# A change to a kernel

A Trainium2 kernel in Tile. Each change is traced through the code before it is run; then its result is given, and at the end why.

## The reference

~~~python
import jax, jax.numpy as jnp
from jax import lax
import numpy as np
D_MODEL = 2048
BATCH = 1
SEQ = 256
DEPTH = 2
CHUNK = 64
MIX_A = D_MODEL
MIX_B = D_MODEL
MIX = MIX_A + MIX_B
H_A = 8
DV_A = MIX_A // H_A
DK_A = DV_A // 2
QK_A = H_A * DK_A
H_B = 8
DB = MIX_B // H_B
CONV_W = 4
LRU_C = 8.0
EPS = 1e-6
SEG_SIZES = [2 * QK_A, MIX_A, MIX_A, MIX_A, H_A, H_A, MIX_B, MIX_B]
SPLIT_AT = [int(s) for s in np.cumsum(SEG_SIZES)[:-1]]
N_IN = int(sum(SEG_SIZES))
kernel_name = "hymba_style_mlstm_rglru_trunk"
def rms_norm(x, g):
    x32 = x.astype(jnp.float32)
    y = x32 * lax.rsqrt(jnp.mean(x32 * x32, axis=-1, keepdims=True) + EPS)
    return (y * g.astype(jnp.float32)).astype(x.dtype)
def causal_dwconv(x, w):
    c = x.shape[-1]
    return lax.conv_general_dilated(
        x, w[:, None, :].astype(x.dtype), window_strides=(1,), padding=[(CONV_W - 1, 0)],
        dimension_numbers=("NWC", "WIO", "NWC"), feature_group_count=c)
def mlstm_chunkwise(q, k, v, i_pre, log_f):
    b_, s_, h_, dk = q.shape
    dv = v.shape[-1]
    nc = s_ // CHUNK
    def chunks(t):
        return t.reshape(b_, nc, CHUNK, h_, t.shape[-1]).transpose(1, 0, 3, 2, 4)
    def gchunks(t):
        return t.reshape(b_, nc, CHUNK, h_).transpose(1, 0, 3, 2)
    causal = jnp.tril(jnp.ones((CHUNK, CHUNK), dtype=bool))
    def step(carry, xs):
        c_st, n_st, m_st = carry
        qc, kc, vc, ic, fc = xs
        bcum = jnp.cumsum(fc, axis=-1)
        dmat = jnp.where(causal, bcum[..., :, None] - bcum[..., None, :] + ic[..., None, :], -jnp.inf)
        inter = bcum + m_st[..., None]
        m_t = jnp.maximum(inter, jnp.max(dmat, axis=-1))
        w_inter = jnp.exp(inter - m_t)
        sc = jnp.einsum("bhtk,bhsk->bhts", qc, kc) * jnp.exp(dmat - m_t[..., None])
        num = jnp.einsum("bhts,bhsv->bhtv", sc, vc) + w_inter[..., None] * jnp.einsum("bhtk,bhkv->bhtv", qc, c_st)
        den = jnp.sum(sc, axis=-1) + w_inter * jnp.einsum("bhtk,bhk->bht", qc, n_st)
        hc = num / jnp.maximum(jnp.abs(den), jnp.exp(-m_t))[..., None]
        b_last = bcum[..., -1]
        g = b_last[..., None] - bcum + ic
        m_new = jnp.maximum(b_last + m_st, jnp.max(g, axis=-1))
        decay = jnp.exp(b_last + m_st - m_new)
        wk = jnp.exp(g - m_new[..., None])
        c_new = decay[..., None, None] * c_st + jnp.einsum("bhs,bhsk,bhsv->bhkv", wk, kc, vc)
        n_new = decay[..., None] * n_st + jnp.einsum("bhs,bhsk->bhk", wk, kc)
        return (c_new, n_new, m_new), hc
    init = (jnp.zeros((b_, h_, dk, dv), jnp.float32),
            jnp.zeros((b_, h_, dk), jnp.float32),
            jnp.zeros((b_, h_), jnp.float32))
    _, hs = lax.scan(step, init, (chunks(q), chunks(k), chunks(v), gchunks(i_pre), gchunks(log_f)))
    return hs.transpose(1, 0, 3, 2, 4).reshape(b_, s_, h_, dv)
def rg_lru(x, w_a, b_a, w_x, b_x, lam):
    b_, s_, _ = x.shape
    xh = x.reshape(b_, s_, H_B, DB)
    r = jax.nn.sigmoid(jnp.einsum("bshi,hij->bshj", xh, w_a.astype(jnp.float32)).reshape(b_, s_, MIX_B)
                       + b_a.astype(jnp.float32))
    i = jax.nn.sigmoid(jnp.einsum("bshi,hij->bshj", xh, w_x.astype(jnp.float32)).reshape(b_, s_, MIX_B)
                       + b_x.astype(jnp.float32))
    log_a = -LRU_C * r * jax.nn.softplus(-lam.astype(jnp.float32))
    a = jnp.exp(log_a)
    u = x * i * jnp.sqrt(-jnp.expm1(2.0 * log_a))
    def combine(left, right):
        a1, h1 = left
        a2, h2 = right
        return a1 * a2, a2 * h1 + h2
    _, h = lax.associative_scan(combine, (a, u), axis=1)
    return h
def hybrid_layer(x, norm_g, w_in, i_bias, f_bias, qk_conv, head_norm_g,
                 lru_conv_w, lru_conv_b, w_a, b_a, w_x, b_x, lam, w_out):
    b_, s_, _ = x.shape
    f32 = jnp.float32
    u = rms_norm(x, norm_g)
    p = u @ w_in
    qk, v, o, z_a, ig, fg, xb, z_b = jnp.split(p, SPLIT_AT, axis=-1)
    qk = jax.nn.silu(causal_dwconv(qk, qk_conv))
    q, k = jnp.split(qk, 2, axis=-1)
    q = q.reshape(b_, s_, H_A, DK_A).astype(f32)
    k = k.reshape(b_, s_, H_A, DK_A).astype(f32) * (DK_A ** -0.5)
    v = v.reshape(b_, s_, H_A, DV_A).astype(f32)
    i_pre = ig.astype(f32) + i_bias.astype(f32)
    log_f = jax.nn.log_sigmoid(fg.astype(f32) + f_bias.astype(f32))
    h = mlstm_chunkwise(q, k, v, i_pre, log_f)
    h = h * jax.nn.sigmoid(o.astype(f32)).reshape(b_, s_, H_A, DV_A)
    mu = jnp.mean(h, axis=-1, keepdims=True)
    var = jnp.mean(jnp.square(h - mu), axis=-1, keepdims=True)
    h = ((h - mu) * lax.rsqrt(var + EPS)).reshape(b_, s_, MIX_A) * head_norm_g.astype(f32)
    y_a = h.astype(x.dtype) * jax.nn.silu(z_a)
    xc = causal_dwconv(xb, lru_conv_w) + lru_conv_b
    y_b = rg_lru(xc.astype(f32), w_a, b_a, w_x, b_x, lam).astype(x.dtype) * jax.nn.silu(z_b)
    return x + jnp.concatenate([y_a, y_b], axis=-1) @ w_out
def setup_inputs(seed: int = 0) -> dict:
    key = jax.random.key(seed)
    ks = jax.random.split(key, 20)
    f32 = jnp.float32
    n = lambda k, shp: jax.random.normal(k, shp, f32)
    u_lam = jax.random.uniform(ks[13], (DEPTH, MIX_B), f32, 0.9, 0.999)
    s_lam = u_lam ** (1.0 / LRU_C)
    return {
        "x": n(ks[0], (BATCH, SEQ, D_MODEL)),
        "norm_g": 1.0 + 0.02 * n(ks[1], (DEPTH, D_MODEL)),
        "w_in": n(ks[2], (DEPTH, D_MODEL, N_IN)) * (D_MODEL ** -0.5),
        "i_bias": 0.1 * n(ks[3], (DEPTH, H_A)),
        "f_bias": jnp.linspace(3.0, 6.0, H_A, dtype=f32)[None, :] + 0.1 * n(ks[4], (DEPTH, H_A)),
        "qk_conv": n(ks[5], (DEPTH, CONV_W, 2 * QK_A)) * (CONV_W ** -0.5),
        "head_norm_g": 1.0 + 0.02 * n(ks[6], (DEPTH, MIX_A)),
        "lru_conv_w": n(ks[7], (DEPTH, CONV_W, MIX_B)) * (CONV_W ** -0.5),
        "lru_conv_b": 0.02 * n(ks[8], (DEPTH, MIX_B)),
        "w_a": n(ks[9], (DEPTH, H_B, DB, DB)) * (DB ** -0.5),
        "b_a": 0.02 * n(ks[10], (DEPTH, MIX_B)),
        "w_x": n(ks[11], (DEPTH, H_B, DB, DB)) * (DB ** -0.5),
        "b_x": 0.02 * n(ks[12], (DEPTH, MIX_B)),
        "lam": jnp.log(s_lam) - jnp.log1p(-s_lam),
        "w_out": n(ks[14], (DEPTH, MIX, D_MODEL)) * (MIX ** -0.5),
        "final_g": 1.0 + 0.02 * n(ks[15], (D_MODEL,)),
    }
def reference(x, norm_g, w_in, i_bias, f_bias, qk_conv, head_norm_g,
              lru_conv_w, lru_conv_b, w_a, b_a, w_x, b_x, lam, w_out, final_g):
    for l in range(DEPTH):
        x = hybrid_layer(x, norm_g[l], w_in[l], i_bias[l], f_bias[l], qk_conv[l], head_norm_g[l],
                         lru_conv_w[l], lru_conv_b[l], w_a[l], b_a[l], w_x[l], b_x[l], lam[l], w_out[l])
    return rms_norm(x, final_g)
_drawn_inputs = setup_inputs
def setup_inputs(seed=0):
    import zlib
    import numpy as np
    out = dict(_drawn_inputs(seed))
    spreads = {}
    factors = {'i_bias': 27.637, 'head_norm_g': 4.782, 'b_a': 64.0, 'b_x': 39.946, 'final_g': 7.561}
    for name, (base, spread) in spreads.items():
        noise = np.random.default_rng([zlib.crc32(name.encode()), seed]).standard_normal(out[name].shape)
        drawn = base * np.exp(spread * noise) if base else spread * noise
        out[name] = __import__('jax').numpy.asarray(drawn.astype(out[name].dtype))
    for name, factor in factors.items():
        out[name] = (out[name] * factor).astype(out[name].dtype)
    return out
~~~

## The kernel

This version passes the check below. Parts that the changes do not touch are left out, as marked.

~~~python
from collections import deque
from contextlib import ExitStack
import concourse.bass as bass
import concourse.tile as tile
from concourse import mybir
from concourse._compat import with_exitstack
F32 = mybir.dt.float32
F32R = mybir.dt.float32r
AF = mybir.ActivationFunctionType
ALU = mybir.AluOpType
AX = mybir.AxisListType
PSUM = bass.MemoryType.PSUM
P = 128
D = 2048
T = 256
KT = D // P
DEPTH = 2
NH = 8
NG = 4
EPS = 1e-6
DK_SCALE = 128.0 ** -0.5
C_QK, C_V, C_O, C_Z, C_XB, C_ZB = 0, 2048, 4096, 6144, 8208, 10256
O_NG, O_HG, O_QKW, O_LW, O_LB, O_BA, O_BX, O_LAM, NPAR = 0, 16, 32, 96, 160, 176, 192, 208, 224
AHEAD = 3
LANDING = 4
BORDER = 7
def _nunits(item):
    return {"in": 4, "out": 2, "gate": 1, "last": 8}[item[0]]
def _sequence():
    def units(item):
        return [(item, j) for j in range(_nunits(item))]
# ... lines 32 to 50 left out
def _plan():
    return list(dict.fromkeys(item for item, _ in _sequence()))
def _blocks():
    at, n = {}, 0
    for item in _plan():
        for j in range(_nunits(item)):
            at[item, j] = n
            n += 1
    return at
def _by_channel(l, kind, g):
    return (kind, g) == ("zb", NG - 1)
@with_exitstack
def tile_trunk(ctx, tc, x, xt, par, gw, gb, ws, final_g, out):
    nc = tc.nc
    V, S, G, PE = nc.vector, nc.scalar, nc.gpsimd, nc.tensor
    const = ctx.enter_context(tc.tile_pool(name="const", bufs=1))
    wraw = ctx.enter_context(tc.tile_pool(name="wraw", bufs=3))
    wsp = ctx.enter_context(tc.tile_pool(name="wsp", bufs=4))
    act = ctx.enter_context(tc.tile_pool(name="act", bufs=1))
    work = ctx.enter_context(tc.tile_pool(name="work", bufs=1))
    small = ctx.enter_context(tc.tile_pool(name="small", bufs=2))
    dram = ctx.enter_context(tc.tile_pool(name="dram", bufs=1, space=bass.MemoryType.DRAM))
    psum = ctx.enter_context(tc.tile_pool(name="psum", bufs=1, space=PSUM))
    st = {"nload": 0, "credit": 0.0, "nprep": 0, "pair": 0, "aux": 0}
    def aux(name):
        st["aux"] = 1 - st["aux"]
        return psum.tile([P, 512], F32, tag=f"aux{st['aux']}", name=name, bufs=2)
    def new_acc():
        st["pair"] = 1 - st["pair"]
        return psum.tile([P, 2, 512], F32, tag=f"acc{st['pair']}", name="acc")
    warm = const.tile([P, 1], F32, name="warm")
    V.memset(warm, 0.0)
    S.copy(out=warm, in_=warm)
    xd = [dram.tile([P, 2, 512], F32, name=f"x_d{c}") for c in range(4)]
    def new_x_acc():
        st["xa"] = act.tile([P, 2, D], F32, tag="xacc", name="x_acc")
    def load_x_acc():
        new_x_acc()
        for c in range(4):
            nc.sync.dma_start(out=st["xa"][:, :, 512 * c : 512 * c + 512], in_=xd[c])
    def store_x(c):
        S.dma_start(out=xd[c], in_=st["xa"][:, :, 512 * c : 512 * c + 512])
# ... lines 93 to 96 left out
    pars = const.tile([P, DEPTH, NPAR], F32, name="pars")
    S.dma_start(out=pars[:, 0, 0:16], in_=par[:, 0:16])
    S.dma_start(out=pars[:, 0, 16:NPAR], in_=par[:, 16:NPAR])
    S.dma_start(out=pars[:, 1, :], in_=par[:, NPAR : 2 * NPAR])
    XTAGS = ("sA", "sC", "sD", "sE")
    def load_xt(c, b):
        if b == 0:
            xT_parts.append(work.tile([P, 4, T], F32, tag=XTAGS[c], name=f"xp{c}"))
        k = 4 * c + 2 * b
        nc.sync.dma_start(out=xT_parts[c][:, 2 * b : 2 * b + 2, :], in_=xtv[:, k : k + 2, :])
    def load_x(c):
        if c == 0:
            nc.sync.dma_start(out=gbs, in_=gb.rearrange("h (l c) -> h l c", l=DEPTH))
            for l in range(DEPTH):
                nc.sync.dma_start(out=gwr[l], in_=gw[l])
            new_ss()
        cs = slice(512 * c, 512 * c + 512)
        nc.sync.dma_start(out=st["xa"][:, :, cs], in_=xv[:, :, cs])
    def use_x(c):
        square_sum(c)
        store_x(c)
        if c == 3:
            st["x_in"] = True
    gbs = const.tile([NH, DEPTH, 2], F32, name="gbs")
    gwr = [small.tile([P, KT, 16], F32, tag="gwr", name=f"gwr{l}") for l in range(DEPTH)]
    ones = const.tile([NH, 1], F32, name="ones")
    G.memset(ones, 1.0)
    epst = const.tile([P, 1], F32, name="epst")
    G.memset(epst, EPS)
    def tt_(o, a, b, op):
        return V.tensor_tensor(out=o, in0=a, in1=b, op=op)
    def stt(o, a, s, b, op0, op1):
        return V.scalar_tensor_tensor(out=o, in0=a, scalar=s, in1=b, op0=op0, op1=op1)
    def ts_(o, a, s1, op0, s2=None, op1=None):
        if s2 is None:
            return V.tensor_scalar(out=o, in0=a, scalar1=s1, scalar2=None, op0=op0)
        return V.tensor_scalar(out=o, in0=a, scalar1=s1, scalar2=s2, op0=op0, op1=op1)
    def log1p_exp_half(x_, tl):
        z = tl("z")
        stt(z, x_, -1.0, x_, ALU.mult, ALU.min)
        S.activation(out=z, in_=z, func=AF.Exp)
        d = tl("d")
        ts_(d, z, 2.0, ALU.add)
        V.reciprocal(out=d, in_=d)
        s = tl("s")
        tt_(s, z, d, ALU.mult)
        s2 = z
        tt_(s2, s, s, ALU.mult)
        p = d
        ts_(p, s2, 1.0 / 15, ALU.mult)
        for c in (13, 11, 9, 7, 5, 3):
            stt(p, p, 1.0 / c, s2, ALU.add, ALU.mult)
        stt(p, p, 1.0, s, ALU.add, ALU.mult)
        return p
    sp4 = const.tile([P, DEPTH, 16], F32, name="sp4")
    sp8 = const.tile([P, DEPTH, 16], F32, name="sp8")
    lam = pars[:, :, O_LAM : O_LAM + 16]
    def tl_lam(nm):
        return small.tile([P, DEPTH, 16], F32, tag=f"lam_{nm}", name=f"lam_{nm}", bufs=1)
    def lam_gen():
        ql = log1p_exp_half(lam, tl_lam)
        nl = tl_lam("n")
        ts_(nl, lam, -4.0, ALU.mult, 0.0, ALU.max)
        stt(sp4, ql, 8.0, nl, ALU.mult, ALU.add)
        ts_(sp8, sp4, -2.0, ALU.mult)
        yield 1.5
    def order(ins, prev):
        tc.add_manual_dep(ins.ins, prev.ins.name,
                          mybir.DependencyInfo(mybir.DependencyClass.NoSync, mybir.DependencyReason.DATA),
                          reason="an order of the program")
    def here(ins, after="wL"):
        order(ins, st[after])
    bg = deque()
    timed = []
    def pump(budget):
        st["credit"] = min(st["credit"] + budget, budget)
        i = 0
        while i < len(bg) and st["credit"] > 0:
            try:
                c = next(bg[i])
            except StopIteration:
                del bg[i]
                continue
            if c is None:
                break
            if c == "wait":
                i += 1
            else:
                st["credit"] -= c
    def require(key):
        i = 0
        while key not in st:
            i = step(i)
    def step(i):
        i %= len(bg)
        try:
            return i + 1 if next(bg[i]) == "wait" else 0
        except StopIteration:
            del bg[i]
            return 0
    def drain():
        i = 0
        while bg:
            i = step(i)
    halves = []
    seq, blocks = _sequence(), _blocks()
    def load_unit(hf):
        n = st["nload"]
        st["nload"] += 1
        item, j = hf["at"]
        raw = hf["box"]["raw"] = wraw.tile([P, 2048], F32, tag="raw", name="raw")
        if n < 4:
# ... lines 209 to 223 left out
    def add_unit(mms, before=None, after=None, paired=False, own=None):
        box = {}
        halves.append([dict(box=box, i=i, mm=mms[i], split=None, paired=paired, own=own and own[i],
                            before=before if i == 0 else None, after=after if i == 1 else None) for i in range(2)])
    def prepare(hf):
# ... lines 229 to 241 left out
        if hf["own"]:
            H, L = hf["own"]()
        else:
            H = wsp.tile([P, 2, 512], F32R, tag="H", name="wH")
            L = wsp.tile([P, 2, 512], F32R, tag="L", name="wL")
        for o in ((slice(0, 1), slice(1, 2)) if n == 0 else (slice(0, 2),)):
            st["wH"] = S.copy(out=H[:, o], in_=r[:, o])
            st["wL"] = tt_(L[:, o], r[:, o], H.bitcast(F32)[:, o], ALU.subtract)
        hf["split"] = (H.rearrange("p s n -> p (s n)"), L.rearrange("p s n -> p (s n)"))
# ... lines 251 to 267 left out
    def mm_b(acc, k0, first, last):
        def f(H, L):
            Hv = H.rearrange("p (k c) -> p k c", k=4)
            Lv = L.rearrange("p (k c) -> p k c", k=4)
            ps = acc()
            xs = st["x"]
            for W, part in ((Hv, 0), (Lv, 1)):
                for k in range(4):
                    moving = xs[:, k0 + k].rearrange("p a t -> p (a t)") if part == 0 else xs[:, k0 + k, 0, :]
                    for ct in range(2):
                        PE.matmul(ps[:, ct, T * part : 2 * T], W[:, k, P * ct : P * ct + P], moving,
                                  start=first and k == 0 and part == 0, stop=last and k == 3 and part == 1,
                                  skip_group_check=True)
        return f
    def chunk_in(l, kind, g, postfn, beforefn=None):
        def make_acc():
            box = {}
            def acc():
                if "t" not in box:
                    box["t"] = new_acc()
                return box["t"]
            return acc
# ... lines 290 to 303 left out
    def bc(ap2, n):
        return ap2.unsqueeze(1).to_broadcast([P, n, T])
    rb_d = [dram.tile([2, P], F32, name=f"rb_d{l}") for l in range(DEPTH)]
    def rms_stats(l):
        ss = st["ss"]
        ms = small.tile([P, 2], F32, tag="ms", name="ms")
        V.tensor_reduce(out=ms, in_=ss, axis=AX.X, op=ALU.add)
        rows = small.tile([P, 32], F32, tag="rstd", name="rstd")
        G.memset(rows, 0.0)
        rstd = rows[:, 0:2]
        S.activation(out=rstd, in_=ms, func=AF.Sqrt, bias=epst, scale=1.0 / D)
        V.reciprocal(out=rstd, in_=rstd)
        st["rstd", l] = rstd
        turned = small.tile([P, 32], F32, tag="rstdT", name="rstdT", bufs=1)
# ... lines 318 to 320 left out
    def rms_bcast(l):
        rb = small.tile([P, T], F32, tag="rb", name="rb", bufs=1)
        G.dma_start(out=rb, in_=rb_d[l].rearrange("t p -> (t p)").partition_broadcast(P))
        st["rb", l] = rb
    def new_ss():
        st["ss"] = small.tile([P, 2, 4], F32, tag="ss", name="ss", bufs=1)
    def square_sum(c):
        for t in range(2):
            junk = work.tile([P, 512], F32, tag="sF", name="junk")
            S.activation(out=junk, in_=st["xa"][:, t, 512 * c : 512 * c + 512], func=AF.Square,
                         accum_out=st["ss"][:, t, c : c + 1])
    def conv(x_, o, ct, wcol, l, bias):
        wv = pars[:, l, wcol : wcol + 4]
        if bias is None:
            S.activation(out=o[:, ct, :], in_=x_[:, ct, :], func=AF.Copy, scale=wv[:, 3:4])
        else:
            S.activation(out=o[:, ct, :], in_=x_[:, ct, :], func=AF.Identity, scale=wv[:, 3:4], bias=bias)
        for d in (1, 2, 3):
            stt(o[:, ct, d:T], x_[:, ct, 0 : T - d], wv[:, 3 - d : 4 - d], o[:, ct, d:T], ALU.mult, ALU.add)
    def new_tok():
        return work.tile([P, 4, 4, 2, 32], F32, tag="tok", name="tok")
    def by_block(tok, t):
        return tok[:, :, :, t, :].rearrange("p m c j -> p c m j")
    def to_channels(l, acc):
        require(("rstd", l))
        rstd = st["rstd", l]
        tok = new_tok()
        for t in range(2):
            S.activation(out=by_block(tok, t), in_=acc[:, t, :].rearrange("p (c m j) -> p c m j", c=4, m=4),
                         func=AF.Copy, scale=rstd[:, t : t + 1])
        return swapped(tok)
    def swapped(tok, blk=None):
        if blk is None:
            blk = work.tile([P, 4, 256], F32, tag="blk", name="blk")
        fr = work.tile([P, 4, 4, 2, 32], F32, tag="fr", name="fr", bufs=2)
        V.transpose(out=blk.rearrange("p m n -> p (m n)"), in_=tok.rearrange("p m c t j -> p (m c t j)"))
        moved = dram.tile([P, 4, 256], F32, tag="moved", name="moved", bufs=2)
        for a in range(4):
            nc.sync.dma_start(out=moved[:, a].rearrange("(m j) n -> j m n", m=4), in_=blk[32 * a : 32 * a + 32])
        G.dma_start(out=fr.rearrange("p a c t i -> p a (c t i)"), in_=moved)
        return fr
    def pieces(fr):
        return fr.rearrange("p a c t i -> p (c t) a i")
    def whole(t_):
        return t_.rearrange("p c (t a i) -> p (c t) a i", t=2, a=4)
    def split_channels(fr, scale, H, L):
        ch = new_tok().rearrange("p m c t j -> p m (c t j)")
        for ct in range(4):
            S.activation(out=ch[:, ct].rearrange("p (t a i) -> p t a i", t=2, a=4),
                         in_=fr[:, :, ct].rearrange("p a t i -> p t a i"), func=AF.Copy, scale=scale[:, ct : ct + 1])
        S.copy(out=H, in_=ch)
        tt_(L, ch, H.bitcast(F32), ALU.subtract)
    def joined(fr):
        ch = work.tile([P, 4, T], F32, tag="ch", name="ch")
        S.copy(out=whole(ch), in_=pieces(fr))
        return ch
    def evac_b(l, o, acc):
        require(("rb", l))
        S.copy(out=o, in_=acc[:, :, 0:T])
        tt_(o, o, acc[:, :, T : 2 * T], ALU.add)
        tt_(o, o, bc(st["rb", l], 2), ALU.mult)
        st["credit"] -= 1.2
    nG_d = [dram.tile([NH, T], F32, name=f"nG_d{l}") for l in range(DEPTH)]
    def gates(l):
        gr = gwr[l]
        st["gwp"] = []
        for i in range(2):
            gwp = act.tile([P, KT // 2, 104], F32R, tag=("yaH", "yaL")[i], name="gwp")
            G.memset(gwp.bitcast(F32), 0.0)
            kts = slice(8 * i, 8 * i + 8)
            for s in range(2):
                hs, ls = slice(32 * s, 32 * s + 8), slice(64 + 32 * s, 72 + 32 * s)
                S.copy(out=gwp[:, :, hs], in_=gr[:, kts, 8 * s : 8 * s + 8])
                tt_(gwp[:, :, ls], gr[:, kts, 8 * s : 8 * s + 8], gwp.bitcast(F32)[:, :, hs], ALU.subtract)
            st["gwp"].append(gwp)
    def gates_mm(l):
        ps = aux("ps_g")
        for kt in range(KT):
            m = PE.matmul(ps[0:104, :], st["gwp"][kt // 8][:, kt % 8, :], st["x"][:, kt].rearrange("p a t -> p (a t)"),
                          start=kt == 0, stop=kt == KT - 1)
            if kt == 0:
                order(m, st["mm"])
        st["ps_g"] = ps
    def gates_gen(l):
        ps, rb = st["ps_g"], st["rb", l]
        scs = work.tile([P, 8, T], F32, tag="xcs", name="scs")
        def sc(nm):
            return scs[0:NH, "ifzsd".index(nm), :]
        gi, x_ = sc("i"), sc("f")
        t_ = sc("z")
        here(tt_(x_, ps[32:40, T : 2 * T], rb[32:40, :], ALU.mult))
        tt_(gi, ps[32:40, 0:T], rb[32:40, :], ALU.mult)
        tt_(x_, x_, gi, ALU.add)
        tt_(t_, ps[96:104, 0:T], rb[96:104, :], ALU.mult)
        stt(x_, x_, gbs[:, l, 1:2], t_, ALU.add, ALU.add)
        t_ = sc("s")
        tt_(gi, ps[0:8, 0:T], rb[0:8, :], ALU.mult)
        for rows, half in ((slice(0, 8), slice(T, 2 * T)), (slice(64, 72), slice(0, T))):
            tt_(t_, ps[rows, half], rb[rows, :], ALU.mult)
            tt_(gi, gi, t_, ALU.add)
        yield 0.6
        q = log1p_exp_half(x_, sc)
        yield 4
        ts_(q, q, -2.0, ALU.mult)
        stt(x_, x_, 0.0, q, ALU.min, ALU.add)
        Fc = sc("z")
        V.tensor_tensor_scan(out=Fc, data0=ones.to_broadcast([NH, T]), data1=x_, initial=0.0, op0=ALU.mult, op1=ALU.add)
        sT = scs[0:64, 5, :]
        G.memset(sT, 0.0)
        stt(sT[0:8, :], gi, gbs[:, l, 0:1], Fc, ALU.add, ALU.subtract)
        Gm = sc("s")
        V.tensor_tensor_scan(out=Gm, data0=sT[0:8, :], data1=sT[0:8, :], initial=0.0, op0=ALU.max, op1=ALU.max)
        stt(sT[32:40, :], Fc, -1.0, Gm, ALU.mult, ALU.subtract)
        nG = sc("d")
        ts_(nG, Gm, -1.0, ALU.mult)
        nc.gpsimd.dma_start(out=nG_d[l], in_=nG)
        st["sT"], st["sb"] = sT, scs[0:64, 6, :]
        yield 3
    def gates_tr(l):
        sT = st["sT"]
        for _ in range(2):
            yield "wait"
        sb = st["sb"]
        V.transpose(out=sb, in_=sT)
        sv = sb.rearrange("p (t a i) -> p t a i", t=2, a=4)
        at = [small.tile([P, 2, NH], F32, tag=f"at{q_}", name=f"at{q_}", bufs=1) for q_ in range(2)]
        for q_ in range(2):
            for a in range(4):
                rows = slice(32 * a, 32 * a + 32)
                G.dma_start(out=at[q_][rows], in_=sv[32 * q_ : 32 * q_ + 32, :, a, 0:NH])
        yield 0.3
        for _ in range(LANDING + 2):
            yield "wait"
        here(S.activation(out=at[1], in_=at[1], func=AF.Exp), "wH")
        st["aT", l], st["em", l] = at
    def e_gen(l, g):
        nb = small.tile([P, 2, T], F32, tag="nb", name="nb", bufs=1)
        src = nG_d[l][2 * g : 2 * g + 2, :].rearrange("h t -> (h t)").partition_broadcast(P)
        nc.gpsimd.dma_start(out=nb.rearrange("p h t -> p (h t)"), in_=src)
        yield None
        yield None
        while ("aT", l) not in st:
            yield "wait"
        E = small.tile([P, 2, 384], F32, tag="E", name="E", bufs=1)
        aT = st["aT", l]
        for h in range(2):
            hd = 2 * g + h
            e = ts_(E[:, h, 0:256], nb[:, h, :], aT[:, 0, hd : hd + 1], ALU.add, 0.0, ALU.min)
            if h == 0:
                here(e)
            ts_(E[:, h, 256:384], nb[:, h, 128:256], aT[:, 1, hd : hd + 1], ALU.add, 0.0, ALU.min)
        yield 0.7
        S.activation(out=E, in_=E, func=AF.Exp)
        for h in range(2):
            for o in (0, 256):
                G.affine_select(out=E[:, h, o : o + 128], in_=E[:, h, o : o + 128], pattern=[[1, 128]],
                                compare_op=ALU.is_ge, fill=0.0, base=0, channel_multiplier=-1)
        st["E", l, g] = E
        yield 0.1
    def mm3(o, aH, aL, bH, bL, first=True, last=True):
        PE.matmul(o, aH, bH, start=first, stop=False)
        PE.matmul(o, aH, bL, start=False, stop=False)
        PE.matmul(o, aL, bH, start=False, stop=last)
    def o_post(l, g, acc):
        if g > 0:
            require(("lru", l, g - 1))
        so = work.tile([P, 2, 512], F32, tag="sA", name="so")
        require(("rstd", l))
        rstd = st["rstd", l]
        for t in range(2):
            S.activation(out=so[:, t, :], in_=acc[t], func=AF.Sigmoid, scale=rstd[:, t : t + 1])
        st["so", l, g] = so
    def v_post(l, g, acc):
        vH = work.tile([P, 2, 2, 258], F32R, tag="sB", name="vH")
        vL = work.tile([P, 2, 2, 258], F32R, tag="sF", name="vL")
        require(("rstd", l))
        rstd = st["rstd", l]
        G.memset(vH.bitcast(F32)[:, :, :, 256:258], 1.0)
        G.memset(vL.bitcast(F32)[:, :, :, 256:258], 0.0)
        for t in range(2):
            av = acc[t].rearrange("p (h c) -> p h c", h=2)
            S.activation(out=vH[:, t, :, 0:256], in_=av, func=AF.Copy, scale=rstd[:, t : t + 1])
            stt(vL[:, t, :, 0:256], av, rstd[:, t : t + 1], vH.bitcast(F32)[:, t, :, 0:256], ALU.mult, ALU.subtract)
        st["v", l, g] = (vH, vL)
    def qk_post(l, g, acc):
        bg.append(e_gen(l, g))
        fr = to_channels(l, acc)
        def gen():
            for _ in range(LANDING):
                yield "wait"
            ch = joined(fr)
            yield 0.3
            qc = work.tile([P, 4, T], F32, tag="c4", name="qc", bufs=2)
            sg = work.tile([P, 4, T], F32, tag="sC", name="qsg")
            for ct in range(4):
                conv(ch, qc, ct, O_QKW + 4 * (8 * (ct % 2) + 2 * g + ct // 2), l, None)
                yield 1.2
            S.activation(out=sg, in_=qc, func=AF.Sigmoid)
            tt_(qc, qc, sg, ALU.mult)
            yield 1.2
            q = work.tile([P, 4, 2, T], F32R, tag="qs", name="qks")
# ... lines 522 to 524 left out
            for _ in range(3):
                yield "wait"
            while ("E", l, g) not in st or ("v", l, g) not in st:
                yield "wait"
            E, em, so, (vH, vL) = st["E", l, g], st["em", l], st["so", l, g], st["v", l, g]
            Pt = work.tile([P, 2, 384], F32, tag="Pt", name="Pt")
            for h in range(2):
                for b in range(2):
                    n_ = T - P * b
                    ps, ss_, ts__ = aux("ps_S"), slice(P * b, P * b + P), slice(P * b, T)
                    both = ps[:, 0 : 2 * n_].rearrange("p (a t) -> p a t", a=2)
                    PE.matmul(both, q[:, 2 * h + 1, 0, ss_], q[:, 2 * h, :, ts__], start=True, stop=False,
                              skip_group_check=True)
                    PE.matmul(ps[:, 0:n_], q[:, 2 * h + 1, 1, ss_], q[:, 2 * h, 0, ts__], start=False, stop=True,
                              skip_group_check=True)
                    part = slice(T * b, T * b + n_)
                    stt(Pt[:, h, part], ps[:, n_ : 2 * n_], DK_SCALE, E[:, h, part], ALU.mult, ALU.mult)
                    stt(E[:, h, part], ps[:, 0:n_], DK_SCALE, E[:, h, part], ALU.mult, ALU.mult)
                tt_(Pt[:, h, :], Pt[:, h, :], E[:, h, :], ALU.add)
                yield 1.0
            PH = work.tile([P, 2, 384], F32R, tag="sD", name="PH")
            PL = work.tile([P, 2, 384], F32R, tag="sC", name="PL")
# ... lines 547 to 549 left out
            for _ in range(3):
                yield "wait"
            hh = work.tile([P, 2, 2, 256], F32, tag="sE", name="hh")
            mv = small.tile([P, 2, 2, 2], F32, tag="mv", name="mv", bufs=1)
            for h in range(2):
# ... lines 555 to 562 left out
                for t in range(2):
                    pn = pns[t]
                    dn = small.tile([P, 1], F32, tag="dn", name="dn")
                    stt(dn, pn[:, 256:257], -1.0, em[:, t, 2 * g + h : 2 * g + h + 1], ALU.mult, ALU.max)
                    tt_(dn, dn, pn[:, 256:257], ALU.max)
                    V.reciprocal(out=dn, in_=dn)
                    stt(hh[:, t, h, :], pn[:, 0:256], dn, so[:, t, 256 * h : 256 * h + 256], ALU.mult, ALU.mult)
                    bs = small.tile([P, 6], F32, tag="bs", name="bs")
# ... lines 571 to 573 left out
            sd = small.tile([P, 2, 2], F32, tag="sd", name="sd", bufs=1)
            S.activation(out=sd, in_=mv[:, :, :, 1], func=AF.Sqrt, bias=epst)
            V.reciprocal(out=sd, in_=sd)
            for hd in range(2):
                for t in range(2):
                    ts_(hh[:, t, hd, :], hh[:, t, hd, :], mv[:, t, hd, 0:1], ALU.subtract, sd[:, t, hd : hd + 1],
                        ALU.mult)
            st["hn", l, g] = hh
            yield 1.0
        bg.append(gen())
    def z_post(l, g, acc):
# ... lines 585 to 587 left out
        sz = work.tile([P, 2, 512], F32, tag="sC", name="sz")
        za = work.tile([P, 2, 512], F32, tag="sD", name="za")
        for t in range(2):
            S.activation(out=sz[:, t, :], in_=acc[:, t, :], func=AF.Sigmoid, scale=rstd[:, t : t + 1])
            stt(za[:, t, :], acc[:, t, :], rstd[:, t : t + 1], sz[:, t, :], ALU.mult, ALU.mult)
        yH = act.tile([P, 4, T], F32R, tag="yaH", name="yaH")
        yL = act.tile([P, 4, T], F32R, tag="yaL", name="yaL")
        st["ya", l, g] = (yH, yL)
        def gen():
            hh = st["hn", l, g]
            tok = new_tok()
            for t in range(2):
                tt_(by_block(tok, t), hh[:, t].rearrange("p h (c m j) -> p (h c) m j", c=2, m=4),
                    za[:, t, :].rearrange("p (c m j) -> p c m j", c=4, m=4), ALU.mult)
            st["hz", l, g] = True
            fr = swapped(tok)
            yield 2.6
            for _ in range(LANDING):
                yield "wait"
            split_channels(fr, pars[:, l, O_HG + 4 * g : O_HG + 4 * g + 4], yH, yL)
            yield 1.2
            st["yT", l, g] = True
        bg.append(gen())
    def xb_post(l, g, acc):
        fr = to_channels(l, acc)
        def gen():
            for _ in range(LANDING):
                yield "wait"
            ch = joined(fr)
            yield 0.3
            xc = work.tile([P, 4, T], F32, tag="c4", name="xc", bufs=2)
            xs = work.tile([P, 4, 2, T], F32R, tag="xcs", name="xcs")
# ... lines 620 to 630 left out
    def gate_half(l, g, which):
        def f(H, L):
# ... lines 633 to 635 left out
            o_t = work.tile([P, 4, T], F32, tag="sA" if which == 0 else "sB", name=f"gate{which}")
            for b in range(2):
                ps = aux("ps_gt")
                for j in range(2):
                    jl = slice(P * j, P * j + P)
                    o = ps[:, T * j : T * j + T]
                    for i in range(2):
                        ib = 2 * b + i
                        for W, a in ((Hv, 0), (Hv, 1), (Lv, 0)):
                            PE.matmul(o, W[:, ib, jl], xs[:, ib, a, :], start=j == 0 and i == 0 and W is Hv and a == 0,
                                      stop=i == 1 and W is Lv, skip_group_check=True)
                for j in range(2):
                    ct = 2 * b + j
                    off = (O_BA if which == 0 else O_BX) + 4 * g + ct
                    st["sig"] = S.activation(out=o_t[:, ct, :], in_=ps[:, T * j : T * j + T], func=AF.Sigmoid,
                                             bias=pars[:, l, off : off + 1])
            st["gate", which] = o_t
        return f
    def gate_post(l, g):
        def gen():
            xc, _ = st["xc", l, g]
            r, ig = st["gate", 0], st["gate", 1]
            Dt = work.tile([P, 4, T], F32, tag="sC", name="Dt")
            for ct in range(4):
                tix = 4 * g + ct
                e = S.activation(out=Dt[:, ct, :], in_=r[:, ct, :], func=AF.Exp, scale=sp8[:, l, tix : tix + 1])
                order(e, st["sig"])
                if ct % 2:
                    yield 0.7
            for ct in range(4):
                tix = 4 * g + ct
                S.activation(out=r[:, ct, :], in_=r[:, ct, :], func=AF.Tanh, scale=sp4[:, l, tix : tix + 1])
                if ct % 2:
                    yield 0.7
            a = work.tile([P, 4, T], F32, tag="sD", name="a")
            yield 0
            tt_(ig, ig, xc, ALU.mult)
            yield 1.1
            ts_(Dt, Dt, 0.5, ALU.mult, 0.5, ALU.add)
            yield 0.6
            stt(a, r, 1.0, Dt, ALU.add, ALU.mult)
            yield 1.1
            stt(Dt, a, 2.0, Dt, ALU.subtract, ALU.mult)
            yield 1.1
            S.activation(out=r, in_=r, func=AF.Sqrt, scale=4.0)
            ts_(a, Dt, -2.0, ALU.mult, -1.0, ALU.add)
            yield 0.6
            stt(ig, ig, -1.0, Dt, ALU.mult, ALU.mult)
# ... lines 684 to 686 left out
            for ct in range(4):
                V.tensor_tensor_scan(out=xc[:, ct, :], data0=a[:, ct, :], data1=ig[:, ct, :], initial=0.0,
                                     op0=ALU.mult, op1=ALU.add)
                yield 0.6
            st["lru", l, g] = True
        bg.append(gen())
    def zb_post(l, g, acc):
        fr = to_channels(l, acc)
        def gen():
            for _ in range(LANDING):
                yield "wait"
            while ("lru", l, g) not in st or ("hz", l, g) not in st:
                yield "wait"
            xc, _ = st["xc", l, g]
            sg = work.tile([P, 4, T], F32, tag="sE", name="zsg")
            zb = work.tile([P, 4, T], F32, tag="ch", name="zb")
            yH = act.tile([P, 4, T], F32R, tag="ybH", name="ybH")
            yL = act.tile([P, 4, T], F32R, tag="ybL", name="ybL")
            S.activation(out=whole(sg), in_=pieces(fr), func=AF.Sigmoid)
            tt_(whole(zb), whole(sg), pieces(fr), ALU.mult)
            yield 1.2
# ... lines 708 to 714 left out
            st["yb", l, g] = (yH, yL)
            st["ybT", l, g] = True
        bg.append(gen())
    def zb_post_c(l, g, acc, s_):
        if s_ == 0:
            require(("hz", l, g))
            st["zb", l, g] = work.tile([P, 4, T], F32, tag="sE", name="zb")
            yH = act.tile([P, 4, T], F32R, tag="ybH", name="ybH")
            yL = act.tile([P, 4, T], F32R, tag="ybL", name="ybL")
# ... lines 724 to 728 left out
        def gen():
            xc, _ = st["xc", l, g]
            sg = work.tile([P, 2, T], F32, tag="sF", name="zsg")
            S.activation(out=sg, in_=zb[:, sl_, :], func=AF.Sigmoid)
            tt_(sg, zb[:, sl_, :], sg, ALU.mult)
            yield 0.6
# ... lines 735 to 738 left out
            if s_ == 1:
                st["ybT", l, g] = True
            yield 0.6
        bg.append(gen())
    def split_xT(l, c, src, kts):
        for j, kt in enumerate(kts):
            ng = pars[:, l, O_NG + kt : O_NG + kt + 1]
            xn = st["x_n"]
            S.activation(out=xn[:, kt, 0, :], in_=src[:, j, :], func=AF.Copy, scale=ng)
            stt(xn[:, kt, 1, :], src[:, j, :], ng, xn.bitcast(F32)[:, kt, 0, :], ALU.mult, ALU.subtract)
    def new_xT():
        st["x_n"] = act.tile([P, KT, 2, T], F32R, tag="x", name="x_s")
    def gate_before(l, g):
        require(("xc", l, g))
        if g == NG - 1:
            load_x_acc()
    def out_chunk(l, g, c):
        box = {}
        def acc():
            if "t" not in box:
                box["t"] = new_acc()
            return box["t"]
        cs = slice(512 * c, 512 * c + 512)
        def postfn():
            ps = acc()
            if g < NG - 1:
                stage = act.tile([P, 2, 512], F32, tag="stage", name="stage")
                S.copy(out=stage, in_=ps)
                G.dma_start(out=xd[c], in_=stage, accum_op=ALU.add)
                return
            if c == 0:
# ... lines 770 to 772 left out
            if c % 2:
                two = work.tile([P, 2, 1024], F32, tag="qs", name="tokblk")
# ... lines 775 to 779 left out
            if c == 3:
                tt_(xs, xs, ps, ALU.add)
            for t in range(2):
                xt_ = x_acc[:, t, cs].rearrange("p (c m j) -> p c m j", c=4, m=4)
                if c == 3:
                    S.copy(out=by_block(tok, t), in_=xt_)
                else:
                    tt_(by_block(tok, t), xt_, ps[:, t, :].rearrange("p (c m j) -> p c m j", c=4, m=4), ALU.add)
            if c < 3:
                tt_(xs, xs, ps, ALU.add)
            fr = swapped(tok, blk)
            square_sum(c)
            store_x(c)
            def split():
                xn = st["x_n"][:, 4 * c : 4 * c + 4]
                split_channels(fr, pars[:, l + 1, O_NG + 4 * c : O_NG + 4 * c + 4], xn[:, :, 0, :], xn[:, :, 1, :])
                st["xT", l + 1, c] = True
            timed.append((st["n"] + BORDER, split))
        for half_src in range(2):
# ... lines 799 to 803 left out
    def layer_start(l):
        def before(u):
            if l > 0:
                st["x"] = st["x_n"]
                assert ("xT", l, u) in st
        return before
    def emit_in(l, kind, g):
        def first_gen(acc):
            while "x_in" not in st:
                yield None
            gates(l)
# ... lines 815 to 820 left out
            for _ in range(5 - 3 * l):
                yield None
            yield from gates_gen(l)
            if l == 0:
                yield from lam_gen()
            yield from gates_tr(l)
        posts = {"o": o_post, "v": v_post, "qk": qk_post, "xb": xb_post, "z": z_post,
                 "zb": zb_post_c if _by_channel(l, kind, g) else zb_post}
# ... lines 829 to 833 left out
    def last_out(l, g):
# ... lines 835 to 838 left out
        def load_fg():
            for i, tag in enumerate(("sA", "sC")):
                t_ = work.tile([P, 1024], F32, tag=tag, name=f"fg{i}")
                G.dma_start(out=t_, in_=final_g[1024 * i : 1024 * i + 1024].partition_broadcast(P))
                fg.append(t_)
        def acc(c, t):
            if (c, t) not in accs:
                if c < 2:
                    a = new_acc()
                    accs[c, 0], accs[c, 1] = a[:, 0, :], a[:, 1, :]
                else:
                    accs[c, t] = aux("acc_x")
            return accs[c, t]
        def products(o, kp, t, H, L, cs, start, stop):
            Hv = H.rearrange("p (k c) -> p k c", k=2)
            Lv = L.rearrange("p (k c) -> p k c", k=2)
            yH, yL = st["ya" if kp < 2 else "yb", l, g]
            tsl = slice(P * t, P * t + P)
            for k in range(2):
                kt = 2 * (kp % 2) + k
                PE.matmul(o, yH[:, kt, tsl], Hv[:, k, cs], start=start and k == 0, stop=False)
                PE.matmul(o, yH[:, kt, tsl], Lv[:, k, cs], start=False, stop=False)
                PE.matmul(o, yL[:, kt, tsl], Hv[:, k, cs], start=False, stop=stop and k == 1)
        def mms(kp, c, t, H, L):
            products(acc(c, t), kp, t, H, L, slice(0, 512), kp == 0, kp == (1 if (c, t) == (3, 1) else 3))
        def add(c, t, ps, at=0):
            xs = st["xa"][:, t, 512 * c + at : 512 * c + at + ps.shape[-1]]
            tt_(xs, xs, ps, ALU.add)
            return xs
        def square(xs, t, slot):
            junk = work.tile([P, 512], F32, tag="sF", name="junk")
            S.activation(out=junk[:, 0 : xs.shape[-1]], in_=xs, func=AF.Square,
                         accum_out=st["ssf"][:, t, slot : slot + 1])
        def add_in(c, t):
            xs = add(c, t, acc(c, t))
            square(xs, t, c)
            if c < 3:
                G.tensor_tensor(out=xs, in0=xs, in1=fg[c // 2][:, 512 * (c % 2) : 512 * (c % 2) + 512], op=ALU.mult)
        def last_columns():
            for b in range(2):
                cs = slice(256 * b, 256 * b + 256)
                ps = new_acc()[:, 0, 0:256]
                for kp in (2, 3):
                    products(ps, kp, 1, *kept[kp][3], cs, kp == 2, kp == 3)
                square(add(3, 1, ps, 256 * b), 1, 3 + b)
        def finish(t):
            ms = small.tile([P, 1], F32, tag="ms", name="ms")
            V.tensor_reduce(out=ms, in_=st["ssf"][:, t, 0 : 4 + t], axis=AX.X, op=ALU.add)
            rs = small.tile([P, 1], F32, tag="rs", name="rs")
            S.activation(out=rs, in_=ms, func=AF.Sqrt, bias=epst, scale=1.0 / D)
            V.reciprocal(out=rs, in_=rs)
            for c in (2, 0, 3, 1):
# ... lines 891 to 894 left out
                elif c == 2:
                    ts_(xs, xs, rs, ALU.mult)
                else:
                    S.activation(out=xs, in_=xs, func=AF.Copy, scale=rs)
                (S if (c, t) == (1, 1) else nc.sync).dma_start(out=ov[:, t, cs], in_=xs)
        def half_fn(kp, c):
            def f(H, L):
                if kp == 0 and c == 0:
                    st["ssf"] = small.tile([P, 2, 5], F32, tag="ssf", name="ssf", bufs=1)
# ... lines 904 to 913 left out
                if c == 0:
                    early = small.tile([P, 1], F32, tag="early", name="early", bufs=1)
                    S.activation(out=early, in_=st["ssf"][:, 0, 0:1], func=AF.Sqrt)
                if c == 3:
                    add(3, 1, acc(3, 1))
                    finish(0)
                    for c_ in range(3):
# ... lines 921 to 926 left out
        def own(c):
            def f():
                if c == 0:
                    st["own"] = act.tile([P, 4, 2, 2, 512], F32R, tag="x", name="w_own")
                return st["own"][:, c, 0], st["own"][:, c, 1]
            return f
# ... lines 933 to 938 left out
    for item in dict.fromkeys(i for i, _ in seq):
# ... lines 940 to 950 left out
        units[item] = halves
    order_ = [dict(hf, at=(item, j)) for item, j in seq for hf in units[item][j]]
    nprep = 0
    for n, hf in enumerate(order_):
        st["n"] = n
        while nprep < len(order_) and nprep <= n + AHEAD:
            while st["nload"] < len(order_) // 2 and st["nload"] <= (nprep + 5) // 2:
                load_unit(order_[2 * st["nload"]])
            prepare(order_[nprep])
# ... lines 960 to 964 left out
        if hf["after"]:
            hf["after"]()
        while timed and timed[0][0] <= n:
            timed.pop(0)[1]()
        pump(1.05 if len(bg) <= 2 else 2.6)
# ... lines 970 to 986 left out
    def out(l, g, c):
        for src in range(2):
            units.append([("w_out", l, (sl(2048 * src + 512 * g + 256 * i, 256), [sl(512 * c, 512)]))
                          for i in range(2)])
# ... lines 991 to 1005 left out
def _layout(i):
    import numpy as np
    f = {k: np.asarray(v) for k, v in i.items()}
    def cols(a):
        return a.reshape(DEPTH, KT, P).transpose(2, 0, 1)
    def taps(a):
        return a.reshape(DEPTH, 4, KT, P).transpose(3, 0, 2, 1).reshape(P, DEPTH, KT * 4)
    par = np.concatenate([cols(f["norm_g"]), cols(f["head_norm_g"]), taps(f["qk_conv"]), taps(f["lru_conv_w"]),
                          cols(f["lru_conv_b"]), cols(f["b_a"]), cols(f["b_x"]), cols(f["lam"])], axis=2)
    x = f["x"].reshape(T, D)
    gw = f["w_in"][:, :, 8192:8208].reshape(DEPTH, KT, P, 16).transpose(0, 2, 1, 3)
# ... lines 1017 to 1031 left out
def kernel(**inputs):
# ... lines 1033 to 1039 left out
    for name, a in _layout(inputs).items():
        a = _np.ascontiguousarray(a)
        arrays[f"in_{name}_dram"] = a
        args.append(nc.dram_tensor(f"in_{name}_dram", a.shape, _mybir.dt.from_np(a.dtype), kind="ExternalInput").ap())
    args.append(nc.dram_tensor("out_0_dram", (T, D), _mybir.dt.from_np(_np.dtype("float32")), kind="ExternalOutput").ap())
# ... lines 1045 to 1049 left out
~~~

## The check

Each version is built for the chip and then run in the instruction-level simulator with its race detector on. The run must end, and the outputs must be finite and agree with the reference within bounds. A version can fail by a data race, a semaphore race, a deadlock, NaN or inf, wrong values, a read of memory that it has not written, or a refusal by the build. The simulator fills memory that was never written with NaN and refuses most reads of bytes that still belong to an earlier tile. Tile gives a tile its slot at its first write; tiles of one tag take their slots in the order in which the code first writes them, while other ready work may be reordered; a deadlock over slots is found when the kernel is built.

## Change 1, to the kernel above

~~~diff
--- before.py
+++ after.py
@@ -131,22 +131,27 @@
         if s2 is None:
             return V.tensor_scalar(out=o, in0=a, scalar1=s1, scalar2=None, op0=op0)
         return V.tensor_scalar(out=o, in0=a, scalar1=s1, scalar2=s2, op0=op0, op1=op1)
-    def log1p_exp_half(x_, tl):
+    def log1p_exp_half(x_, tl, pause):
         z = tl("z")
         stt(z, x_, -1.0, x_, ALU.mult, ALU.min)
         S.activation(out=z, in_=z, func=AF.Exp)
+        yield pause
         d = tl("d")
         ts_(d, z, 2.0, ALU.add)
         V.reciprocal(out=d, in_=d)
         s = tl("s")
         tt_(s, z, d, ALU.mult)
+        yield pause
         s2 = z
         tt_(s2, s, s, ALU.mult)
         p = d
         ts_(p, s2, 1.0 / 15, ALU.mult)
         for c in (13, 11, 9, 7, 5, 3):
             stt(p, p, 1.0 / c, s2, ALU.add, ALU.mult)
+            if c in (13, 7):
+                yield pause
         stt(p, p, 1.0, s, ALU.add, ALU.mult)
+        yield pause
         return p
     sp4 = const.tile([P, DEPTH, 16], F32, name="sp4")
     sp8 = const.tile([P, DEPTH, 16], F32, name="sp8")
@@ -154,7 +159,7 @@
     def tl_lam(nm):
         return small.tile([P, DEPTH, 16], F32, tag=f"lam_{nm}", name=f"lam_{nm}", bufs=1)
     def lam_gen():
-        ql = log1p_exp_half(lam, tl_lam)
+        ql = yield from log1p_exp_half(lam, tl_lam, 0.2)
         nl = tl_lam("n")
         ts_(nl, lam, -4.0, ALU.mult, 0.0, ALU.max)
         stt(sp4, ql, 8.0, nl, ALU.mult, ALU.add)
@@ -419,13 +424,13 @@
             tt_(t_, ps[rows, half], rb[rows, :], ALU.mult)
             tt_(gi, gi, t_, ALU.add)
         yield 0.6
-        q = log1p_exp_half(x_, sc)
-        yield 4
+        q = yield from log1p_exp_half(x_, sc, "wait")
         ts_(q, q, -2.0, ALU.mult)
         stt(x_, x_, 0.0, q, ALU.min, ALU.add)
         Fc = sc("z")
         V.tensor_tensor_scan(out=Fc, data0=ones.to_broadcast([NH, T]), data1=x_, initial=0.0, op0=ALU.mult, op1=ALU.add)
         sT = scs[0:64, 5, :]
+        yield "wait"
         G.memset(sT, 0.0)
         stt(sT[0:8, :], gi, gbs[:, l, 0:1], Fc, ALU.add, ALU.subtract)
         Gm = sc("s")
@@ -434,12 +439,11 @@
         nG = sc("d")
         ts_(nG, Gm, -1.0, ALU.mult)
         nc.gpsimd.dma_start(out=nG_d[l], in_=nG)
+        st["nG", l] = True
         st["sT"], st["sb"] = sT, scs[0:64, 6, :]
-        yield 3
+        yield "wait"
     def gates_tr(l):
         sT = st["sT"]
-        for _ in range(2):
-            yield "wait"
         sb = st["sb"]
         V.transpose(out=sb, in_=sT)
         sv = sb.rearrange("p (t a i) -> p t a i", t=2, a=4)
@@ -449,11 +453,12 @@
                 rows = slice(32 * a, 32 * a + 32)
                 G.dma_start(out=at[q_][rows], in_=sv[32 * q_ : 32 * q_ + 32, :, a, 0:NH])
         yield 0.3
-        for _ in range(LANDING + 2):
+        for _ in range(LANDING + 1):
             yield "wait"
-        here(S.activation(out=at[1], in_=at[1], func=AF.Exp), "wH")
         st["aT", l], st["em", l] = at
     def e_gen(l, g):
+        while ("nG", l) not in st:
+            yield "wait"
         nb = small.tile([P, 2, T], F32, tag="nb", name="nb", bufs=1)
         src = nG_d[l][2 * g : 2 * g + 2, :].rearrange("h t -> (h t)").partition_broadcast(P)
         nc.gpsimd.dma_start(out=nb.rearrange("p h t -> p (h t)"), in_=src)
@@ -465,11 +470,11 @@
         aT = st["aT", l]
         for h in range(2):
             hd = 2 * g + h
-            e = ts_(E[:, h, 0:256], nb[:, h, :], aT[:, 0, hd : hd + 1], ALU.add, 0.0, ALU.min)
-            if h == 0:
-                here(e)
-            ts_(E[:, h, 256:384], nb[:, h, 128:256], aT[:, 1, hd : hd + 1], ALU.add, 0.0, ALU.min)
+            here(ts_(E[:, h, 0:256], nb[:, h, :], aT[:, 0, hd : hd + 1], ALU.add, 0.0, ALU.min))
+            here(ts_(E[:, h, 256:384], nb[:, h, 128:256], aT[:, 1, hd : hd + 1], ALU.add, 0.0, ALU.min))
         yield 0.7
+        if g == 0:
+            S.activation(out=st["em", l], in_=st["em", l], func=AF.Exp)
         S.activation(out=E, in_=E, func=AF.Exp)
         for h in range(2):
             for o in (0, 256):
~~~

### Trace

1. The diff, hunk by hunk.
- `log1p_exp_half` becomes a generator with five pauses: after Exp, after `s`, at c=13, at c=7 and before `return p`. It touches `z`, `d`, `s`.
- `lam_gen` delegates to it with pause 0.2, touching the `lam_*` tiles, `sp4` and `sp8`.
- `gates_gen` delegates with pause "wait". `yield 4` goes, a "wait" comes before `G.memset(sT, 0.0)`, `st["nG", l]` is set after the `nG_d` store, and `yield 3` becomes "wait". The buffer is `scs`, tag "xcs", one slot.
- `gates_tr` loses two waits before the transpose and one of the six after the DMAs. The Exp of `at[1]` and its `here` go away.
- `e_gen` first waits for `("nG", l)`. All four `ts_` calls get `here`. With g == 0 it does the Exp of `st["em", l]` in place.

2. Generator mechanics. `return p` after the last `yield pause` gives the value of `yield from`, so `ql` and `q` receive `p`. The two printed callers are both converted. `first_gen` uses `yield from gates_gen(l)`, which passes the "wait" strings up to `pump`. There "wait" does `i += 1`, a number lowers the credit, and None breaks. In `step`, "wait" returns i+1 and anything else returns 0. Strings never reach `st["credit"] -= c`. `lam_gen` yields 0.2 five times and then 1.5, all numbers.

3. Do the slices of `scs` still hold what later lines need across the pauses? Indices are i=0, f=1, z=2, s=3, d=4, with sT=5 and sb=6.
- `z` (2) is written, `d` (4) is z+2 then its reciprocal, and `s` (3) is z·d. `s2` overwrites 2 and `p` overwrites 4.
- After the return, `q` is 4 and `x_` (1) takes min(x,0)+q. `Fc` reuses 2, `Gm` reuses 3 and `nG` reuses 4 after `q` was read.
- `gi` (0) is written before the first pause and read at `stt(sT[0:8, :], gi, ...)`.
No other generator names this tile before `st["sT"]` is set, so the contents survive. `ps` and `rb` are read only before `yield 0.6`, so the PSUM tile `ps_g` is not held any longer than before.

4. Can another tile of tag "xcs" be first written while `scs` still has uses to come? That could be a slot deadlock: the new tile waits for the release of `scs`, and nothing moves if V's later `scs` instructions depend on work behind it.
- The other user is `xb_post`'s `xs = work.tile(..., tag="xcs", name="xcs")`, reached after LANDING = 4 waits, `joined` and `yield 0.3`. The following conv lines are partly left out.
- The window in `first_gen` is now seven pump turns: five pauses, the one before the memset and the last one. `gates_tr` then does the transpose and the eight DMAs that read `sb` in one go; after that `scs` has no further accesses.
- The removed yields 4 and 3 also spanned turns. At budget 1.05, credit after 0.6 and 4 is 0.45 - 4 = -3.55, so four pumps pass before the next step; 3 costs about as many again. At 2.6 it is roughly two and one.
- Thus the window is of similar or somewhat greater length. What differs is that later `bg` entries may run inside it.
- The position of xb in `_sequence` is left out. An in-chunk is four units, eight halves, so eight pumps pass per chunk, and the xb generator needs four more turns of waits. If o, v and qk precede xb in a group, as the tags suggest (`so` and `vH` are inputs of qk's generator), then first_gen, which starts from the first item, is past seven turns before xb gets there.
- Under `require`, each non-wait yield of any generator returns to index 0, so `first_gen` advances on every lap too.
The printed lines show no overlap, but the exact sequence is unseen. This remains the main reservation.

5. May `e_gen` read `nG_d` before it is stored? Formerly no wait lay between the start of `gates_gen` and the store, so a later entry could not pass it. Now it can. The new `while ("nG", l) not in st: yield "wait"` precedes the DMA of `nb`. The key is set directly after `nc.gpsimd.dma_start(out=nG_d[l], in_=nG)`, so the read is traced after the write and Tile orders it. The key carries l, so layer 1 does not pass on layer 0's flag. This closes on that loop.

6. Is `em` read before its Exp? `at[1]` is raw when `st["em", l]` is published. Readers are in `qk_post`'s generator, after `while ("E", l, g) not in st`.
- For g=0 the Exp of em is issued in the same generator, before `st["E", l, g] = E`, so it is traced first.
- For g=1..3: `o_post` does `require(("lru", l, g - 1))`, and e_gen(l,0) also stands earlier in `bg` and leaves its wait on the same key `aT`. It yields 0.7, not "wait", so a later entry cannot pass it between the `ts_` calls and the Exp.
- The Exp runs once per layer, since e_gen(l,0) is created once by `qk_post(l, 0, ...)`.
Applied once and before every reader. E itself uses `aT`, the other tile, so the missing Exp does not touch it.

7. Does the removal of waits in `gates_tr` remove an ordering? These are turns of the Python scheduler, not semaphores. V.transpose reading `sT` after G.memset and the two stt is tracked by Tile, and so are the DMAs from `sb` and the later reads of `at`. The Trainium skill says a DMA's data has landed only with its full semaphore count; Tile supplies that wait for the reader of `at[q_]`. For these accesses only stalls can change.

8. Does `here` form a cycle? `order(ins, st["wL"])` points to a V instruction traced earlier, and the four `ts_` are on V as well. An edge from a traced instruction to a later one on the same engine cannot close a loop by itself. Could the wL instruction depend on this E? It takes `r` and `H` of the weight split and writes `L`, with the slots of `H` and `L` released by matmuls. Those matmuls were traced before it in the order of units, so none needs, through its data, an E traced after it.

9. Is `sp8` read before `lam_gen` writes it? `lam_gen` now comes after seven turns. `gate_post` reads `sp8` in a generator appended after the gate halves. If z comes before the gate halves, `gate_post`'s generator stands behind z's in `bg`, and z's needs qk's `st["hn", l, g]`; that needs E, which needs `aT`. `gates_tr` runs after `lam_gen` within `first_gen`, so `aT` implies `sp8` was traced. z_post's opening lines are left out, yet its generator takes `st["hn", l, g]` directly. In that arrangement sp8 is always ahead.

10. Operands. No new shape, dtype or partition start: em's Exp is [P, 2, NH] in SBUF in place on ScalarE, as before. `sT[32:40]` keeps its two inputs `Fc` and `Gm` both starting at partition 0, which is the same quadrant. Pool growth is zero.

11. Can `require` or `drain` spin? `e_gen` waits on "nG" and "aT", both set by `first_gen` of the same layer, which lies in `bg` and advances on each lap. `step` wraps by `i %= len(bg)`. Progress is certain.

12. Weighing. The arithmetic is unchanged; the guard closes the new overtaking of the `nG_d` read, and em's Exp precedes every reader. The riskiest new access is the `nb` DMA from `nG_d`, closed by `while ("nG", l) not in st`. The remaining doubt is a slot deadlock on "xcs" if xb's tile came inside the longer window of waits; the chunk lengths speak against it. The forecast is a pass.

Verdict before the run: it passes the check (chance of passing: 82 in 100).

### Result

The version passed the check.

## Why change 1 passed

A near version produced NaN or inf:

~~~text
NonfiniteError: nG_d0_101 has 65536 nan elements, 100%
~~~

From that version to this one:

~~~diff
--- before.py
+++ after.py
@@ -440,4 +440,5 @@
         ts_(nG, Gm, -1.0, ALU.mult)
         nc.gpsimd.dma_start(out=nG_d[l], in_=nG)
+        st["nG", l] = True
         st["sT"], st["sb"] = sT, scs[0:64, 6, :]
         yield "wait"
@@ -457,4 +458,6 @@
         st["aT", l], st["em", l] = at
     def e_gen(l, g):
+        while ("nG", l) not in st:
+            yield "wait"
         nb = small.tile([P, 2, T], F32, tag="nb", name="nb", bufs=1)
         src = nG_d[l][2 * g : 2 * g + 2, :].rearrange("h t -> (h t)").partition_broadcast(P)
@@ -468,8 +471,6 @@
         for h in range(2):
             hd = 2 * g + h
-            e = ts_(E[:, h, 0:256], nb[:, h, :], aT[:, 0, hd : hd + 1], ALU.add, 0.0, ALU.min)
-            if h == 0:
-                here(e)
-            ts_(E[:, h, 256:384], nb[:, h, 128:256], aT[:, 1, hd : hd + 1], ALU.add, 0.0, ALU.min)
+            here(ts_(E[:, h, 0:256], nb[:, h, :], aT[:, 0, hd : hd + 1], ALU.add, 0.0, ALU.min))
+            here(ts_(E[:, h, 256:384], nb[:, h, 128:256], aT[:, 1, hd : hd + 1], ALU.add, 0.0, ALU.min))
         yield 0.7
         if g == 0:
~~~

The weak spot is the order of the `nG_d` store and its broadcast load. `gates_gen` now yields "wait" five times inside `log1p_exp_half` and once before the memset, all before the store is traced. On "wait", `pump` does `i += 1` and `step` returns `i + 1`, so an `e_gen` further back in `bg` can run meanwhile.

The near version lacked both the flag and the loop. Its `e_gen` could trace the load of `nb` while the DRAM tile was unwritten. The message fits: `nG_d0_101` points to layer 0, and 65536 NaN elements equal 128 × 2 × 256, the size of `nb`, whereas `nG_d[0]` itself holds 8 × 256 = 2048. Tile derives dependencies from traced accesses, so a later store could not repair that load.

Here `st["nG", l] = True` follows the store, and `while ("nG", l) not in st` precedes the load. The added `here` calls only order V instructions and cannot fill `nb`.

Before the change, `gates_gen` yielded only numbers (0.6, 4, 3). A number keeps `pump` on the same entry or ends its turn, and sends `step` back to 0, so no later entry could pass. The deciding rule comes from the code's scheduler.

`em` is safe as well: `e_gen(l, 0)` traces its Exp before setting `st["E", l, 0]`.

On a chip. No chip run of this version is shown, and a pass in the simulator leaves that open.

The trace in hindsight. The forecast was right. Step 5 decided it: it saw that the waits let `e_gen` overtake the store, and named the loop that prevents it.

Step 4 is false at "At 2.6 it is roughly two and one": from the full credit that it uses for 1.05, 2.6 - 0.6 - 4 = -2.0 needs one pump, and 0.6 - 3 = -2.4 also needs one. The seven turns are right for `gates_gen` alone, but in layer 0 `lam_gen` yields another 2.5 before `gates_tr`. Step 4 also leaves the two removed waits before the transpose out of the old window: at 1.05 that window was 4 + 3 + 2 = 9 turns without `lam_gen`, so "similar or somewhat greater" does not hold there.

Step 4 rested on the unprinted order of the xb chunk, step 9 on that of the gate halves and on unprinted lines of `z_post`, and step 11 on `first_gen`'s unprinted entry into `bg`. The pass settles step 4's doubt about an "xcs" slot deadlock for this build.

To carry over. When numeric yields in a cooperative generator become yields that let later entries run, check every later entry that reads what the generator has not yet written, here a DRAM tile, for a key set after the write.
